# A change to a kernel

A Trainium2 kernel in raw Bass. Each change is traced through the code before it is run; then its result is given, and at the end why.

## The inputs

From the reference program:

~~~python
D_MODEL = 1024
BATCH = 1
SEQ = 256
DEPTH = 2
HEAD_DIM = 64
N_MIXERS = 4
N_HEADS = D_MODEL // (N_MIXERS * HEAD_DIM)
W_A = N_HEADS * HEAD_DIM
W_B = N_HEADS * HEAD_DIM
W_C = N_HEADS * HEAD_DIM
W_D = N_HEADS * HEAD_DIM
D_MIX = W_A + W_B + W_C + W_D
IN_COLS = 3 * W_A + 2 * W_B + 3 * W_C + 3 * W_D
MOBA_BLOCK = 256
MOBA_TOPK = 3
MOBA_Q_CHUNK = 32
SGU_CHUNK = 128
CONV_WIDTH = 3
DILATED_PATTERNS = ((128, 1), (512, 4), (2048, 16))
D_FF = 2816
N_EXPERTS = 8
TOP_K = 2
MOE_BLOCK = 256
N_DENSE = (DEPTH + 1) // 2
N_MOE = DEPTH // 2
RMS_EPS = 1e-6
LN_EPS = 1e-5
ATTN_SCALE = HEAD_DIM ** -0.5
kernel_name = 'hybrid_moba_sgu_conv_dilated_moe_block'
_drawn_inputs = setup_inputs
def setup_inputs(seed: int = 0) -> dict:
    key = jax.random.key(seed)
    ks = jax.random.split(key, 18)
    def nrm(k, shape, scale):
        return jax.random.normal(k, shape, jnp.float32) * scale
    return {
        'x': nrm(ks[0], (BATCH, SEQ, D_MODEL), 1.0),
        'g_mix': 1.0 + nrm(ks[1], (DEPTH, D_MODEL), 0.02),
        'w_in': nrm(ks[2], (DEPTH, D_MODEL, IN_COLS), D_MODEL ** -0.5),
        'sgu_ln_g': 1.0 + nrm(ks[3], (DEPTH, W_B), 0.02),
        'sgu_w': nrm(ks[4], (DEPTH, N_HEADS, SGU_CHUNK, SGU_CHUNK), SGU_CHUNK ** -0.5),
        'sgu_b': nrm(ks[5], (DEPTH, N_HEADS, SGU_CHUNK), 0.02),
        'conv_w': nrm(ks[6], (DEPTH, CONV_WIDTH, W_C), CONV_WIDTH ** -0.5),
        'w_out': nrm(ks[7], (DEPTH, D_MIX, D_MODEL), D_MIX ** -0.5),
        'g_ffn': 1.0 + nrm(ks[8], (DEPTH, D_MODEL), 0.02),
        'dense_w_gate': nrm(ks[9], (N_DENSE, D_MODEL, D_FF), D_MODEL ** -0.5),
        'dense_w_up': nrm(ks[10], (N_DENSE, D_MODEL, D_FF), D_MODEL ** -0.5),
        'dense_w_down': nrm(ks[11], (N_DENSE, D_FF, D_MODEL), D_FF ** -0.5),
        'router_w': nrm(ks[12], (N_MOE, D_MODEL, N_EXPERTS), D_MODEL ** -0.5),
        'moe_w_gate': nrm(ks[13], (N_MOE, N_EXPERTS, D_MODEL, D_FF), D_MODEL ** -0.5),
        'moe_w_up': nrm(ks[14], (N_MOE, N_EXPERTS, D_MODEL, D_FF), D_MODEL ** -0.5),
        'moe_w_down': nrm(ks[15], (N_MOE, N_EXPERTS, D_FF, D_MODEL), D_FF ** -0.5),
        'g_final': 1.0 + nrm(ks[16], (D_MODEL,), 0.02),
    }
def setup_inputs(seed=0):
    import zlib
    import numpy as np
    out = dict(_drawn_inputs(seed))
    spreads = {}
    factors = {'sgu_ln_g': 3.694, 'sgu_b': 3.52, 'g_final': 2.862}
    for name, (base, spread) in spreads.items():
        noise = np.random.default_rng([zlib.crc32(name.encode()), seed]).standard_normal(out[name].shape)
        drawn = base * np.exp(spread * noise) if base else spread * noise
        out[name] = __import__('jax').numpy.asarray(drawn.astype(out[name].dtype))
    for name, factor in factors.items():
        out[name] = (out[name] * factor).astype(out[name].dtype)
    return out
~~~

## The kernel

This version passes the check below. Parts that the changes do not touch are left out, as marked.

~~~python
from contextlib import ExitStack
import concourse.bass as bass
from concourse import mybir
P = 128
TOK = 256
T = TOK // P
D = 1024
KD = D // P
F = 2816
GC = F // 4
HC = GC // 2
UE = 4 * GC
NE = 8
H, DH = 4, 64
W = H * DH
RING = 3
FH = F // 2 // P
C_E, C_IOTA, C_MA, C_MD, C_U, C_ONE, C_CAUS, C_TIE = 0, 258, 386, 642, 898, 1026, 1154, 1282
C_ALL = C_TIE + 64
U_IN, U_OUT, U_DENSE, U_MOE = (0, 39), (11, 50), 15, 54
ORDER = (0, 1, 8, 9, 4, 3, 6, 7, 2, 10, 5)
DENSE = ([(w, 0, i) for i in range(4) for w in "gu"] + [("g", 1, 0), ("u", 1, 0), ("g", 1, 1), ("u", 1, 1),
         ("d", 0, 0), ("d", 0, 1), ("g", 1, 2), ("u", 1, 2), ("g", 1, 3), ("u", 1, 3), ("d", 0, 2), ("d", 0, 3)]
         + [("d", 1, i) for i in range(4)])
U_EXPERT = 24
FAR = 1000.0
T_USES = 8
PASS_USES = NE * T_USES
T_BANK = (4, 5) * 3 + (4, 5, 0, 1, 2, 3)
def flat_pieces(uu, quarters=11, total=4 * FH):
    q0, out = quarters * uu, []
    q, end = q0, min(q0 + quarters, total)
    while q < end:
        n = 2 if q % 2 == 0 and q + 1 < end else 1
        out.append(((q - q0) * 256, q // 4, (q % 4) // 2, (q % 2) * 256, 256 * n))
        q += n
    return out
def build(nc, x, g_mix, w_in, sgu_ln_g, sgu_w, sgu_b, conv_w, w_out, g_ffn, dense_w_gate, dense_w_up, dense_w_down,
          router_w, moe_w_gate, moe_w_up, moe_w_down, g_final, consts, out):
    f32, f32r, i32 = mybir.dt.float32, mybir.dt.float32r, mybir.dt.int32
    ALU, ACT, AX = mybir.AluOpType, mybir.ActivationFunctionType, mybir.AxisListType
    ctx = ExitStack()
    with ctx:
        def sb(name, shape, dt=f32, stack=ctx):
            return stack.enter_context(nc.sbuf_tensor(name, shape, dt))
        def sem(name):
            return ctx.enter_context(nc.semaphore(name))
        raw = sb("raw", [P, RING, UE])
        whi = sb("whi", [P, RING, UE], f32r)
        wlo = sb("wlo", [P, RING, UE], f32r)
        xs = sb("xs", [P, T, D])
        hThi = sb("hThi", [P, KD, TOK], f32r)
        hTlo = sb("hTlo", [P, KD, TOK], f32r)
# ... lines 54 to 88 left out
        sel = sb("sel", [P, T, P], f32r)
# ... lines 90 to 93 left out
        y_hi, y_lo = hThi[:, :, P:TOK], hTlo[:, :, P:TOK]
        aTf = z[:, 0, 0:KD * TOK].rearrange("p (k n) -> p k n", k=KD)
        ps = ctx.enter_context(nc.psum_tensor("ps", [P, 8, 512], f32))
# ... lines 97 to 99 left out
        raw_in = [sem(f"raw_in{i}") for i in range(RING + 1)]
        hi_ready, lo_ready = sem("hi_ready"), sem("lo_ready")
        unit_used = sem("unit_used")
        x_in = [sem("x_in0"), sem("x_in1")]
        e_in, cst_in, gain_in, wr_in = sem("e_in"), sem("cst_in"), sem("gain_in"), sem("wr_in")
        tri_ready = sem("tri_ready")
        mixc_in, sgw_in = sem("mixc_in"), sem("sgw_in")
# ... lines 107 to 120 left out
        h_split, hTf_ready, lg_filled, lg_ready = sem("h_split"), sem("hTf_ready"), sem("lg_filled"), sem("lg_ready")
# ... lines 122 to 125 left out
        t_filled = [sem("t_filled0"), sem("t_filled1")]
        t_freed = [sem("t_freed0"), sem("t_freed1")]
        a_hi = sem("a_hi")
        a_filled, a_freed = sem("a_filled"), sem("a_freed")
        g_filled, g_freed = sem("g_filled"), sem("g_freed")
        m_silu, m_mul, m_yhi, m_y = sem("m_silu"), sem("m_mul"), sem("m_yhi"), sem("m_y")
        c_filled, c_read = sem("c_filled"), sem("c_read")
# ... lines 133 to 137 left out
        def raw_slot(n):
            m = n - U_MOE
            s = m % (RING + 1) if m >= 0 else n % RING
            count = n // RING + 1 if m < 0 else m // (RING + 1) + 1 + (U_MOE // RING if s < RING else 0)
            return s, (raw[:, s, :] if s < RING else raw3[:]), count
        def tp_group(q, b):
            return (0, 2, 1, 3)[b] if q in (1, 4) else b
        def tp_bank(q, b):
            return (2 if q == 3 else 4) + tp_group(q, b)
        gather_bank = (2, 3, 0, 1)
        block = ctx.enter_context(nc.Block())
        x_t = x[0].rearrange("(t p) d -> p t d", p=P)
        out_t = out[0].rearrange("(t p) d -> p t d", p=P)
        def block_src(w, kh, g):
            return w.rearrange("(k p) n -> p k n", p=P)[:, 4 * kh:4 * kh + 4, g * GC:(g + 1) * GC]
        def blk(slot_ap):
            return slot_ap.rearrange("p (k n) -> p k n", k=4)
        @block.sync
        def _(sp):
            def load(n, src, off, block_unit=False):
                s, slot, _ = raw_slot(n)
                if n - U_MOE == RING:
                    sp.wait_ge(y_ready, 14)
                else:
                    sp.wait_ge(lo_ready, off + (n - (RING if n - U_MOE < RING else RING + 1) + 1))
                sp.dma_start(blk(slot) if block_unit else slot, src).then_inc(raw_in[s], 16)
            def gain_load(src, q):
                if q:
                    sp.wait_ge(xg_ready, 4 * q)
                sp.dma_start(gain[:], src.partition_broadcast(P)).then_inc(gain_in, 16)
            def column_load(n, w, rows, c0, width):
                v = w.rearrange("(k p) n -> p k n" if rows == KD else "(p k) n -> p k n", p=P)[:, :, c0:c0 + width]
                s = n % RING
                if n >= RING:
                    sp.wait_ge(lo_ready, n - RING + 1)
                dst = raw[:, s, 0:rows * width].rearrange("p (k n) -> p k n", k=rows)
                sp.dma_start(dst, v).then_inc(raw_in[s], 16)
            def mixer_constants(l):
                if l:
                    sp.wait_ge(y_ready, l * 7)
                sp.dma_start(convb[:], conv_w[l].partition_broadcast(P)).then_inc(mixc_in, 16)
                sp.dma_start(lngb[:], sgu_ln_g[l].partition_broadcast(P)).then_inc(mixc_in, 16)
                sp.dma_start(sgb[:], sgu_b[l].rearrange("g t -> t g"), allow_slow_non_contiguous=True).then_inc(mixc_in, 16)
            def mixer_sgu(l):
                sp.dma_start(sgw[:], sgu_w[l].rearrange("g t s -> t g s")).then_inc(sgw_in, 16)
            def w_in_loads(l, a, b):
                for i in range(a, b):
                    column_load(U_IN[l] + i, w_in[l], KD, ORDER[i] * W, W)
            def w_out_loads(l):
                for i in range(4):
                    column_load(U_OUT[l] + i, w_out[l], KD, i * 256, 256)
            sp.dma_start(cst[:, 0:C_IOTA], consts[:, 0:C_IOTA]).then_inc(e_in, 16)
            gain_load(g_mix[0], 0)
            for half in range(2):
                cols = slice(half * D // 2, (half + 1) * D // 2)
                sp.dma_start(xs[:, :, cols], x_t[:, :, cols]).then_inc(x_in[half], 16)
            w_in_loads(0, 0, 2)
            sp.dma_start(cst[:, C_IOTA:C_ALL], consts[:, C_IOTA:C_ALL]).then_inc(cst_in, 16)
            w_in_loads(0, 2, 3)
            mixer_sgu(0)
# ... lines 198 to 217 left out
            def one(e):
                return slice(e, e + 1) if isinstance(e, int) else bass.ds(e, 1)
# ... lines 220 to 242 left out
            sp.wait_ge(out_done, 16 * T)
        @block.scalar
        def _(act):
            def split(n, off=0, rounds=0):
                s, (rs, slot, count) = n % RING, raw_slot(n)
                act.wait_ge(raw_in[rs], 16 * count + rounds * 16)
                if n >= RING:
                    act.wait_ge(unit_used, off + (n - RING + 1))
                nc.scalar.activation(whi[:, s, :], slot, ACT.Copy).then_inc(hi_ready, 1)
            def split_w(n, width):
                s = n % RING
                act.wait_ge(raw_in[s], 16 * (n // RING + 1))
                if n >= RING:
                    act.wait_ge(unit_used, n - RING + 1)
                nc.scalar.activation(whi[:, s, 0:width], raw[:, s, 0:width], ACT.Copy).then_inc(hi_ready, 1)
            def hi_part(q, b):
                act.wait_ge(tp_filled, 4 * q + b + 1)
                g = tp_group(q, b)
                nc.scalar.activation(hThi[:, 2 * g:2 * g + 2, :],
                                     ps[:, tp_bank(q, b), :].rearrange("p (k n) -> p k n", k=2), ACT.Copy).then_inc(tp_hi, 1)
            def root_table():
                act.wait_ge(warm, 1)
                nc.scalar.activation(small[:, 31:32], small[:, 30:31], ACT.Sqrt).then_inc(act_step, 1)
            def squares(q, piece, cols):
                for t in range(T):
                    if q or piece or t:
                        act.wait_ge(ss_ready, 4 * q + 2 * piece + t)
                    c = 32 * piece + t
                    nc.scalar.activation(yb[:, cols], xs[:, t, cols], ACT.Square, accum_out=small[:, c:c + 1]).then_inc(ss_ready, 1)
            def root(q):
                act.wait_ge(v_ready, q + 1)
                nc.scalar.activation(small[:, 4:6], small[:, 2:4], ACT.Sqrt).then_inc(sd_ready, 1)
            def norm(q, tq, done, count, left, first=0, part=hi_part):
                root_table()
                act.wait_ge(done, count - 1)
                squares(q, 0, slice(0, 3 * D // 4))
                if left:
                    act.wait_ge(unit_used, left)
                for b in range(first, 3):
                    part(tq, b)
                act.wait_ge(done, count)
                squares(q, 1, slice(3 * D // 4, D))
                part(tq, 3)
                root(q)
            def aTf_part(q, b):
                act.wait_ge(tp_filled, 4 * q + b + 1)
                nc.scalar.activation(aTf[:, 2 * b:2 * b + 2, :],
                                     ps[:, tp_bank(q, b), :].rearrange("p (k n) -> p k n", k=2), ACT.Copy).then_inc(hTf_ready, 1)
# ... lines 291 to 359 left out
                            nc.scalar.activation(acts[half][:, t, g * HC:(g + 1) * HC], ps[:, t, 0:HC], ACT.Silu,
                                                 scale=small[:, 6 + t:7 + t]).then_inc(d_silu, 1)
            root_table()
            for b in range(4):
                hi_part(0, b)
            for n in range(2):
                split_w(n, KD * 256)
            squares(0, 0, slice(0, 3 * D // 4))
            squares(0, 1, slice(3 * D // 4, D))
            root(0)
# ... lines 370 to 384 left out
            def gather_copy(count, part):
                act.wait_ge(g_filled, count)
                dst = (hThi, hTlo)[part // 2][:, 4 * (part % 2):4 * (part % 2) + 4, 0:P]
                nc.scalar.activation(dst, ps[:, gather_bank[part], :].rearrange("p (k n) -> p k n", k=4),
                                     ACT.Copy).then_inc(g_freed, 1)
            def expert(base, off, rounds, uses, use_off, k, k0, last):
                use = uses
                for i in range(5, 29):
                    if i % 4 == 1 and i < 20:
                        g = (i - 5) // 4
                        act.wait_ge(unit_used, off + (base + 4 * g + 2))
                        nc.scalar.activation(
                            act_b[:, g * GC:(g + 1) * GC].rearrange("p (h n) -> p h n", h=2),
                            ps[:, 0:2, 0:HC], ACT.Silu).then_inc(m_silu, 1)
                    if not (last and i >= U_EXPERT):
                        split(base + i, off, rounds)
                    if i == 7:
                        for t in range(T):
                            b = use % 2
                            act.wait_ge(t_filled[b], use_off + (use // 2 + 1))
                            nc.scalar.activation(selT[:, t, :], ps[:, 6 + b, 0:P], ACT.Copy).then_inc(t_freed[b], 1)
                            use += 1
                    for j in {12: (0,), 13: (1,), 14: (2,), 19: (3,), 20: (4, 5)}.get(i, ()):
                        half, jj = divmod(j, 3)
                        m = min(4, FH - 4 * jj)
                        if j in (3, 4):
                            bank = j - 3
                            act.wait_ge(a_filled, k * 2 + (2 * k0 + j - 2))
                        else:
                            bank = 6 + use % 2
                            act.wait_ge(t_filled[use % 2], use_off + (use // 2 + 1))
                            use += 1
                        c0 = (half * FH + 4 * jj) * P
                        nc.scalar.activation(aThi[:, c0:c0 + m * P], ps[:, bank, 0:m * P], ACT.Copy).then_inc(a_hi, 1)
                    if not last and 22 <= i < 26:
                        gather_copy(k * 4 + (4 * k0 + i - 17), i - 22)
                    if i == 26:
                        act.wait_ge(unit_used, off + (base + U_EXPERT))
                        nc.scalar.activation(y_hi, ps[:, 4:6, :].rearrange("p b (k n) -> p (b k) n", n=P), ACT.Copy).then_inc(m_yhi, 1)
            def experts(p):
                base, uses = U_MOE + p * NE * U_EXPERT, p * PASS_USES
                if p:
                    for i in range(3):
                        split(base + i)
                for k in range(4):
                    gather_copy(4 * NE * p + k + 1, k)
                for i in range(3, 5):
                    split(base + i)
                with act.Fori(0, NE - 1) as e:
                    nc.scalar.activation(small[:, 31:32], small[:, 30:31], ACT.Silu).then_inc(act_step, 1)
                    expert(base, e * U_EXPERT, e * (U_EXPERT // (RING + 1)), uses, e * (T_USES // 2), e, NE * p, False)
                e = NE - 1
                expert(base + e * U_EXPERT, 0, 0, uses + e * T_USES, 0, e, NE * p, True)
# ... lines 438 to 454 left out
        def _(dve):
            steps = [0]
            def link(ins):
                steps[0] += 1
                ins.then_inc(dve_step, 1)
                dve.wait_ge(dve_step, steps[0])
            def split(n, off=0, width=UE):
                s, (_, slot, _) = n % RING, raw_slot(n)
                dve.wait_ge(hi_ready, off + (n + 1))
                nc.vector.tensor_tensor(wlo[:, s, 0:width], slot[:, 0:width], whi[:, s, 0:width].bitcast(f32),
                                        ALU.subtract).then_inc(lo_ready, 1)
            def inverse_root(v, sd, r, t1, step, done=None):
                step(nc.vector.reciprocal(r, sd))
                step(nc.vector.tensor_tensor(t1, r, r, ALU.mult))
                step(nc.vector.scalar_tensor_tensor(t1, t1, -0.5, v, ALU.mult, ALU.mult))
                last = nc.vector.scalar_tensor_tensor(r, t1, 1.5, r, ALU.add, ALU.mult)
                if done is None:
                    step(last)
                else:
                    last.then_inc(done, 1)
            def gained(q, xg, b):
                if b == 0:
                    dve.wait_ge(gain_in, 16 * (q + 1))
                if q == 0:
                    dve.wait_ge(x_in[b // 2], 16)
                sl = slice(b * 256, (b + 1) * 256)
                nc.vector.tensor_tensor(xg[:, :, sl], xs[:, :, sl], gain[:, sl].unsqueeze(1).to_broadcast([P, T, 256]),
                                        ALU.mult).then_inc(xg_ready, 1)
            def norm(q, tq):
                if tq is not None:
                    for b in range(4):
                        lo_part(tq, b)
                if q == 0:
                    for n in range(2):
                        split(n, width=KD * 256)
                dve.wait_ge(ss_ready, 4 * q + 4)
                link(nc.vector.tensor_tensor(small[:, 2:4], small[:, 0:2], small[:, 32:34], ALU.add))
                nc.vector.tensor_scalar(small[:, 2:4], small[:, 2:4], 1.0 / D, 1e-6, ALU.mult, ALU.add).then_inc(v_ready, 1)
                dve.wait_ge(sd_ready, q + 1)
                inverse_root(small[:, 2:4], small[:, 4:6], small[:, 6:8], small[:, 12:14], link, rs_ready)
            def lo_part(q, b):
                dve.wait_ge(tp_hi, 4 * q + b + 1)
                g = tp_group(q, b)
                nc.vector.tensor_tensor(hTlo[:, 2 * g:2 * g + 2, :],
                                        ps[:, tp_bank(q, b), :].rearrange("p (k n) -> p k n", k=2),
                                        hThi[:, 2 * g:2 * g + 2, :].bitcast(f32),
                                        ALU.subtract).then_inc(tp_lo, 1)
            def heads(ap):
                return ap.unsqueeze(2).to_broadcast([P, H, DH])
            def per_head(ap):
                return ap.rearrange("p (h c) -> p h c", h=H)
# ... lines 506 to 508 left out
                def tap(j):
                    return convb[:, j:j + 1, :].to_broadcast([P, T, W])
# ... lines 511 to 615 left out
                            dve.wait_ge(d_added, 4 + g + 1)
                            gained(2, ymix, g)
            nc.vector.memset(small[:, 30:31], 1.0).then_inc(warm, 1)
            for b in range(4):
                gained(0, ymix, b)
            norm(0, 0)
            split(2, width=KD * 256)
# ... lines 623 to 656 left out
            def select(e):
                for t in range(T):
                    nc.vector.tensor_scalar(sel[:, t, :], iota, slot[:, t, bass.ds(e, 1)], None,
                                            ALU.is_equal).then_inc(sel_ready, 1)
# ... lines 661 to 672 left out
            def a_lo(j, use, seen):
                half, jj = divmod(j, 3)
                m = min(4, FH - 4 * jj)
                bank, done = (j - 3, a_freed) if j in (3, 4) else (6 + use % 2, t_freed[use % 2])
                dve.wait_ge(a_hi, seen)
                c0 = (half * FH + 4 * jj) * P
                nc.vector.tensor_tensor(aTlo[:, c0:c0 + m * P], ps[:, bank, 0:m * P],
                                        aThi[:, c0:c0 + m * P].bitcast(f32), ALU.subtract).then_inc(done, 1)
            def combine_add(bank, part, e, done):
                t, half = divmod(part, 2)
                xpart = xs[:, t, half * 512:(half + 1) * 512]
                nc.vector.scalar_tensor_tensor(xpart, ps[:, bank, :], gate[:, t, bass.ds(e, 1)], xpart,
                                               ALU.mult, ALU.add).then_inc(done, 1)
            def expert(base, off, uses, use_off, e, k, k0, last):
                use = uses
                for i in range(5, 29):
                    if i in (6, 10, 14, 18):
                        g = (i - 6) // 4
                        dve.wait_ge(m_silu, k * 4 + (4 * k0 + g + 1))
                        dve.wait_ge(unit_used, off + (base + 4 * g + 4))
                        a = act_b[:, g * GC:(g + 1) * GC].rearrange("p (h n) -> p h n", h=2)
                        nc.vector.tensor_tensor(a, ps[:, 2:4, 0:HC], a, ALU.mult).then_inc(m_mul, 1)
                    if not (last and i >= U_EXPERT):
                        split(base + i, off)
                    if i == 5:
                        use += 2
                    for j in {12: (0,), 13: (1,), 14: (2,), 19: (3,), 20: (4, 5)}.get(i, ()):
                        a_lo(j, use, k * 6 + (6 * k0 + j + 1))
                        use += j not in (3, 4)
                    if i == 15 and not last:
                        select(e + 1)
                    if i == 26:
                        dve.wait_ge(m_yhi, k + (k0 + 1))
                        nc.vector.tensor_tensor(y_lo, ps[:, 4:6, :].rearrange("p b (k n) -> p (b k) n", n=P), y_hi.bitcast(f32),
                                                ALU.subtract).then_inc(m_y, 1)
                    if i == 27:
                        for part in range(2):
                            dve.wait_ge(t_filled[use % 2], use_off + (use // 2 + 1))
                            combine_add(6 + use % 2, part, e, t_freed[use % 2])
                            use += 1
                    if i == 28:
                        for part in (2, 3):
                            dve.wait_ge(c_filled, k * 2 + (2 * k0 + part - 1))
                            combine_add(2 + part, part, e, c_read)
            def experts(p):
                base, uses = U_MOE + p * NE * U_EXPERT, p * PASS_USES
                if p:
                    select(0)
                for i in range(0 if p else 2, 3):
                    split(base + i)
                for i in range(3, 5):
                    split(base + i)
                with dve.Fori(0, NE - 1) as e:
                    expert(base, e * U_EXPERT, uses, e * (T_USES // 2), e, e, NE * p, False)
                e = NE - 1
                expert(base + e * U_EXPERT, 0, uses + e * T_USES, 0, e, e, NE * p, True)
# ... lines 729 to 745 left out
            def flink(ins):
                last_step[0] += 1
                ins.then_inc(f_step, 1)
                dve.wait_ge(f_step, last_step[0])
# ... lines 750 to 759 left out
        def _(pe):
            def mm(out_ap, lhsT, rhs, start, stop):
                return nc.tensor.matmul(out_ap, lhsT, rhs, start=start, stop=stop)
            def keep_clock(n):
                for _ in range(n):
                    mm(ps[:, 3, 0:HC], whi[:, U_MOE % RING, 0:P], whi[:, U_MOE % RING, 0:HC], True, True)
            def block_unit(n, kh, banks, tiles, off=0):
                s = n % RING
                pe.wait_ge(lo_ready, off + (n + 1))
                for k in range(4):
                    kk = 4 * kh + k
                    first, lastk = kk == 0, kk == KD - 1
                    for t in range(tiles):
                        xh, xl = (h[:, kk, t * P:(t + 1) * P] for h in (hThi, hTlo))
                        for lhsT, w, st, en in ((xh, whi, first, False), (xh, wlo, False, False), (xl, whi, False, lastk)):
                            for h in range(2):
                                c0 = k * GC + h * HC
                                ins = mm(ps[:, banks[t] + h, 0:HC], lhsT, w[:, s, c0:c0 + HC], st, en)
                ins.then_inc(unit_used, 1)
            def flat_unit(n, pieces, hi, lo, banks, tiles, is_first, is_last, off=0):
                s = n % RING
                pe.wait_ge(lo_ready, off + (n + 1))
                for c in sorted({pc[1] for pc in pieces}):
                    row = [pc for pc in pieces if pc[1] == c]
                    for t in range(tiles):
                        for lhsT, w, part in ((hi(c, t), whi, 0), (hi(c, t), wlo, 1), (lo(c, t), whi, 2)):
                            for o, _, half, col, wd in row:
                                ins = mm(ps[:, banks[t] + half, col:col + wd], lhsT, w[:, s, o:o + wd],
                                         is_first(c) and part == 0, is_last(c) and part == 2)
                ins.then_inc(unit_used, 1)
# ... lines 790 to 800 left out
            def parts_of(q):
                def wait(t, j):
                    if t == 0 and j % 2 == 0:
                        pe.wait_ge(tp_lo, 4 * q + j // 2 + 1)
                return wait
            def x_hi(k, t):
                return hThi[:, k, t * P:(t + 1) * P]
            def x_lo(k, t):
                return hTlo[:, k, t * P:(t + 1) * P]
            def transposes(q, b, rows):
                for k in range(2):
                    for t in range(T):
                        c0 = (2 * tp_group(q, b) + k) * P
                        ins = nc.tensor.transpose(ps[:, tp_bank(q, b), (k * T + t) * P:(k * T + t + 1) * P],
                                                  rows[:, t, c0:c0 + P], ident)
                ins.then_inc(tp_filled, 1)
            def x_transposes(q, norm_q, b, rows):
                pe.wait_ge(xg_ready, 4 * norm_q + b + 1)
                transposes(q, b, rows)
            def route(b):
                pe.wait_ge(hTf_ready, b + 1)
                for t in range(T):
                    for k in (2 * b, 2 * b + 1):
                        ins = mm(ps[:, t, 0:NE], aTf[:, k, t * P:(t + 1) * P], wr[:, k, :], k == 0, k == KD - 1)
                return ins
            def mixer(l):
                def y_transposes(b):
                    pe.wait_ge(y_ready, 7 * l + (2, 3, 5, 7)[b])
                    transposes(3 * l + 1, b, ymix)
# ... lines 830 to 849 left out
                def spatial_columns():
                    pe.wait_ge(sgw_masked, l + 1)
                    for g in range(H):
                        ins = nc.tensor.transpose(ps[:, 2, g * P:(g + 1) * P], sgm[:, g, :], ident)
                    ins.then_inc(sgT_filled, 1)
# ... lines 855 to 987 left out
            def room(use, use_off):
                if use >= 2:
                    pe.wait_ge(t_freed[use % 2], use_off + use // 2)
            def read(use, use_off):
                pe.wait_ge(t_freed[use % 2], use_off + (use // 2 + 1))
            def gather(part):
                h = (hhi, hlo)[part // 2]
                for k in range(4):
                    for t in range(T):
                        ins = mm(ps[:, gather_bank[part], k * P:(k + 1) * P], h[:, t, (4 * (part % 2) + k) * P:(4 * (part % 2) + k + 1) * P], sel[:, t, :],
                                 t == 0, t == 1)
                ins.then_inc(g_filled, 1)
            def combine(bank, part, done):
                t, half = divmod(part, 2)
                for y, first in ((y_hi, True), (y_lo, False)):
                    ins = mm(ps[:, bank, :], selT[:, t, :], y[:, 4 * half:4 * half + 4, :], first, not first)
                ins.then_inc(done, 1)
            def a_columns(j, use, use_off):
                half, jj = divmod(j, 3)
                if j in (3, 4):
                    bank, done = j - 3, a_filled
                else:
                    bank, done = 6 + use % 2, t_filled[use % 2]
                    room(use, use_off)
                a = act_b[:, half * FH * P:(half + 1) * FH * P]
                for c in range(min(4, FH - 4 * jj)):
                    ins = nc.tensor.transpose(ps[:, bank, c * P:(c + 1) * P], a[:, 4 * jj + c::FH], ident)
                ins.then_inc(done, 1)
            def moe_unit(i, base, off, uses, use_off):
                n = base + i
                if i % U_EXPERT < 16:
                    j = i % U_EXPERT
                    b0 = (0, 2)[(j % 4) // 2]
                    block_unit(n, j % 2, (b0,), 1, off)
                else:
                    half, uu = divmod(i - 16, 4)
                    flat_unit(n, flat_pieces(uu), lambda c, t: aThi[:, (half * FH + c) * P:(half * FH + c + 1) * P],
                              lambda c, t: aTlo[:, (half * FH + c) * P:(half * FH + c + 1) * P], (4,), 1,
                              lambda c: half == 0 and c == 0, lambda c: half == 1 and c == FH - 1, off)
            def expert(base, off, uses, use_off, k, k0, last):
                use = uses
                for i in range(2, 24 if last else 26):
                    g = (i // 4) % 6
                    if i % 4 == 0 and (i < 16 or i == 24):
                        pe.wait_ge(m_silu, k * 4 + (4 * k0 + (g if i < 16 else 4)))
                    if i in (6, 10, 14):
                        pe.wait_ge(m_mul, k * 4 + (4 * k0 + g))
                    if i == 16:
                        for j in range(3):
                            read(uses + 2 + j, use_off)
                    if i == 20:
                        pe.wait_ge(a_freed, k * 2 + (2 * k0 + 2))
                        read(uses + 5, use_off)
                    if i == 24:
                        pe.wait_ge(g_freed, k * 4 + (4 * k0 + 8))
                    moe_unit(i, base, off, uses, use_off)
                    if i == 4:
                        for t in range(T):
                            room(use, use_off)
                            nc.tensor.transpose(ps[:, 6 + use % 2, 0:P], sel[:, t, :].bitcast(f32), ident).then_inc(t_filled[use % 2], 1)
                            use += 1
                    if i == 9:
                        pe.wait_ge(m_mul, k * 4 + (4 * k0 + 2))
                    if i == 16:
                        pe.wait_ge(m_mul, k * 4 + (4 * k0 + 4))
                    for j in {9: (0,), 10: (1,), 11: (2,), 16: (3,), 17: (4, 5)}.get(i, ()):
                        a_columns(j, use, use_off)
                        use += j not in (3, 4)
                    if not last and 19 <= i < 23:
                        if i == 19:
                            pe.wait_ge(sel_ready, k * 2 + (2 * k0 + 4))
                        if i == 21:
                            pe.wait_ge(a_freed, k * 2 + (2 * k0 + 2))
                        gather(i - 19)
                    if i == 25 or (last and i == 23):
                        pe.wait_ge(m_y, k + (k0 + 1))
                        for part in range(2):
                            room(use, use_off)
                            combine(6 + use % 2, part, t_filled[use % 2])
                            use += 1
                        for part in (2, 3):
                            combine(2 + part, part, c_filled)
            def experts(p):
                base, uses = U_MOE + p * NE * U_EXPERT, p * PASS_USES
                pe.wait_ge(sel_ready, 2 * NE * p + 2)
                for k in range(4):
                    if k == 2 and not p:
                        pe.wait_ge(h_split, 4)
                    gather(k)
                pe.wait_ge(g_freed, 4 * NE * p + 4)
                for i in range(2):
                    moe_unit(i, base, 0, 0, 0)
                with pe.Fori(0, NE - 1) as e:
                    expert(base, e * U_EXPERT, uses, e * (T_USES // 2), e, NE * p, False)
                e = NE - 1
                expert(base + e * U_EXPERT, 0, uses + e * T_USES, 0, e, NE * p, True)
# ... lines 1084 to 1088 left out
_INS = ['x', 'g_mix', 'w_in', 'sgu_ln_g', 'sgu_w', 'sgu_b', 'conv_w', 'w_out', 'g_ffn', 'dense_w_gate', 'dense_w_up',
        'dense_w_down', 'router_w', 'moe_w_gate', 'moe_w_up', 'moe_w_down', 'g_final']
_OUTS = [((1, 256, 1024), 'float32')]
# ... lines 1092 to 1108 left out
def kernel(**inputs):
# ... lines 1110 to 1115 left out
    for name, a in [(n, inputs[n]) for n in _INS] + [('consts', _constants(_np))]:
        a = _np.ascontiguousarray(a)
        arrays[f"in_{name}_dram"] = a
        args.append(nc.dram_tensor(f"in_{name}_dram", a.shape, _mybir.dt.from_np(a.dtype), kind="ExternalInput").ap())
    for i, (shape, dtype) in enumerate(_OUTS):
        dt = _mybir.dt.from_np(_np.dtype(dtype))
        args.append(nc.dram_tensor(f"out_{i}_dram", shape, dt, kind="ExternalOutput").ap())
# ... lines 1123 to 1126 left out
~~~

## The check

Each version is built for the chip and then run in the instruction-level simulator with its race detector on. The run must end, and the outputs must be finite and agree with the reference within bounds. A version can fail by a data race, a semaphore race, a deadlock, NaN or inf, wrong values, a read of memory that it has not written, or a refusal by the build. The simulator fills memory that was never written with NaN and refuses most reads of bytes that still belong to an earlier tile. The race detector takes semaphore waits and drains, with what follows from them, as order. Queue order serves between TensorE's matmuls and transposes, except in the row-tile case below; on another engine it does not order a compute instruction's write after an earlier compute instruction's read, whatever the distance. It also counts as data races, when nothing orders them, two engines on one PSUM bank and 32-partition quadrant, reads included; two matmuls from different row tiles of one tiling mode into one bank and quadrant; and two Pool instructions in which different Q7 cores both read or both write the same 16 partitions, the cores being counted from each operand's start partition. A wait on an engine's compute instruction covers its earlier compute instructions. Most reads of SBUF or PSUM bytes last written under another tensor's name are refused, padding included.

## Change 1, to the kernel above

~~~diff
--- before.py
+++ after.py
@@ -24,6 +24,7 @@
          + [("d", 1, i) for i in range(4)])
 U_EXPERT = 24
 FAR = 1000.0
+LAST_PART = 7 * 256
 T_USES = 8
 PASS_USES = NE * T_USES
 T_BANK = (4, 5) * 3 + (4, 5, 0, 1, 2, 3)
@@ -100,6 +101,7 @@
         raw_in = [sem(f"raw_in{i}") for i in range(RING + 1)]
         hi_ready, lo_ready = sem("hi_ready"), sem("lo_ready")
         unit_used = sem("unit_used")
+        last_hi, last_lo = sem("last_hi"), sem("last_lo")
         x_in = [sem("x_in0"), sem("x_in1")]
         e_in, cst_in, gain_in, wr_in = sem("e_in"), sem("cst_in"), sem("gain_in"), sem("wr_in")
         tri_ready = sem("tri_ready")
@@ -144,7 +146,6 @@
             return (0, 2, 1, 3)[b] if q in (1, 4) else b
         def tp_bank(q, b):
             return (2 if q == 3 else 4) + tp_group(q, b)
-        gather_bank = (2, 3, 0, 1)
         block = ctx.enter_context(nc.Block())
         x_t = x[0].rearrange("(t p) d -> p t d", p=P)
         out_t = out[0].rearrange("(t p) d -> p t d", p=P)
@@ -187,11 +188,12 @@
                 for i in range(4):
                     column_load(U_OUT[l] + i, w_out[l], KD, i * 256, 256)
             sp.dma_start(cst[:, 0:C_IOTA], consts[:, 0:C_IOTA]).then_inc(e_in, 16)
+            w_in_loads(0, 0, 1)
             gain_load(g_mix[0], 0)
             for half in range(2):
                 cols = slice(half * D // 2, (half + 1) * D // 2)
                 sp.dma_start(xs[:, :, cols], x_t[:, :, cols]).then_inc(x_in[half], 16)
-            w_in_loads(0, 0, 2)
+            w_in_loads(0, 1, 2)
             sp.dma_start(cst[:, C_IOTA:C_ALL], consts[:, C_IOTA:C_ALL]).then_inc(cst_in, 16)
             w_in_loads(0, 2, 3)
             mixer_sgu(0)
@@ -243,12 +245,14 @@
             sp.wait_ge(out_done, 16 * T)
         @block.scalar
         def _(act):
-            def split(n, off=0, rounds=0):
+            def split(n, off=0, rounds=0, first_part=0):
                 s, (rs, slot, count) = n % RING, raw_slot(n)
                 act.wait_ge(raw_in[rs], 16 * count + rounds * 16)
                 if n >= RING:
                     act.wait_ge(unit_used, off + (n - RING + 1))
-                nc.scalar.activation(whi[:, s, :], slot, ACT.Copy).then_inc(hi_ready, 1)
+                if first_part:
+                    nc.scalar.activation(whi[:, s, 0:first_part], slot[:, 0:first_part], ACT.Copy).then_inc(last_hi, 1)
+                nc.scalar.activation(whi[:, s, first_part:], slot[:, first_part:], ACT.Copy).then_inc(hi_ready, 1)
             def split_w(n, width):
                 s = n % RING
                 act.wait_ge(raw_in[s], 16 * (n // RING + 1))
@@ -360,10 +364,10 @@
                             nc.scalar.activation(acts[half][:, t, g * HC:(g + 1) * HC], ps[:, t, 0:HC], ACT.Silu,
                                                  scale=small[:, 6 + t:7 + t]).then_inc(d_silu, 1)
             root_table()
+            split_w(0, KD * 256)
             for b in range(4):
                 hi_part(0, b)
-            for n in range(2):
-                split_w(n, KD * 256)
+            split_w(1, KD * 256)
             squares(0, 0, slice(0, 3 * D // 4))
             squares(0, 1, slice(3 * D // 4, D))
             root(0)
@@ -385,7 +389,7 @@
             def gather_copy(count, part):
                 act.wait_ge(g_filled, count)
                 dst = (hThi, hTlo)[part // 2][:, 4 * (part % 2):4 * (part % 2) + 4, 0:P]
-                nc.scalar.activation(dst, ps[:, gather_bank[part], :].rearrange("p (k n) -> p k n", k=4),
+                nc.scalar.activation(dst, ps[:, part, :].rearrange("p (k n) -> p k n", k=4),
                                      ACT.Copy).then_inc(g_freed, 1)
             def expert(base, off, rounds, uses, use_off, k, k0, last):
                 use = uses
@@ -397,7 +401,7 @@
                             act_b[:, g * GC:(g + 1) * GC].rearrange("p (h n) -> p h n", h=2),
                             ps[:, 0:2, 0:HC], ACT.Silu).then_inc(m_silu, 1)
                     if not (last and i >= U_EXPERT):
-                        split(base + i, off, rounds)
+                        split(base + i, off, rounds, LAST_PART if last and i == U_EXPERT - 1 else 0)
                     if i == 7:
                         for t in range(T):
                             b = use % 2
@@ -408,7 +412,7 @@
                         half, jj = divmod(j, 3)
                         m = min(4, FH - 4 * jj)
                         if j in (3, 4):
-                            bank = j - 3
+                            bank = j - 1
                             act.wait_ge(a_filled, k * 2 + (2 * k0 + j - 2))
                         else:
                             bank = 6 + use % 2
@@ -420,7 +424,9 @@
                         gather_copy(k * 4 + (4 * k0 + i - 17), i - 22)
                     if i == 26:
                         act.wait_ge(unit_used, off + (base + U_EXPERT))
-                        nc.scalar.activation(y_hi, ps[:, 4:6, :].rearrange("p b (k n) -> p (b k) n", n=P), ACT.Copy).then_inc(m_yhi, 1)
+                        for half in range(2):
+                            nc.scalar.activation(y_hi[:, 4 * half:4 * half + 4, :],
+                                                 ps[:, 4 + half, :].rearrange("p (k n) -> p k n", n=P), ACT.Copy).then_inc(m_yhi, 1)
             def experts(p):
                 base, uses = U_MOE + p * NE * U_EXPERT, p * PASS_USES
                 if p:
@@ -458,10 +464,10 @@
                 steps[0] += 1
                 ins.then_inc(dve_step, 1)
                 dve.wait_ge(dve_step, steps[0])
-            def split(n, off=0, width=UE):
+            def split(n, off=0, width=UE, start=0):
                 s, (_, slot, _) = n % RING, raw_slot(n)
                 dve.wait_ge(hi_ready, off + (n + 1))
-                nc.vector.tensor_tensor(wlo[:, s, 0:width], slot[:, 0:width], whi[:, s, 0:width].bitcast(f32),
+                nc.vector.tensor_tensor(wlo[:, s, start:width], slot[:, start:width], whi[:, s, start:width].bitcast(f32),
                                         ALU.subtract).then_inc(lo_ready, 1)
             def inverse_root(v, sd, r, t1, step, done=None):
                 step(nc.vector.reciprocal(r, sd))
@@ -485,8 +491,7 @@
                     for b in range(4):
                         lo_part(tq, b)
                 if q == 0:
-                    for n in range(2):
-                        split(n, width=KD * 256)
+                    split(1, width=KD * 256)
                 dve.wait_ge(ss_ready, 4 * q + 4)
                 link(nc.vector.tensor_tensor(small[:, 2:4], small[:, 0:2], small[:, 32:34], ALU.add))
                 nc.vector.tensor_scalar(small[:, 2:4], small[:, 2:4], 1.0 / D, 1e-6, ALU.mult, ALU.add).then_inc(v_ready, 1)
@@ -616,6 +621,7 @@
                             dve.wait_ge(d_added, 4 + g + 1)
                             gained(2, ymix, g)
             nc.vector.memset(small[:, 30:31], 1.0).then_inc(warm, 1)
+            split(0, width=KD * 256)
             for b in range(4):
                 gained(0, ymix, b)
             norm(0, 0)
@@ -673,26 +679,40 @@
             def a_lo(j, use, seen):
                 half, jj = divmod(j, 3)
                 m = min(4, FH - 4 * jj)
-                bank, done = (j - 3, a_freed) if j in (3, 4) else (6 + use % 2, t_freed[use % 2])
+                bank, done = (j - 1, a_freed) if j in (3, 4) else (6 + use % 2, t_freed[use % 2])
                 dve.wait_ge(a_hi, seen)
                 c0 = (half * FH + 4 * jj) * P
                 nc.vector.tensor_tensor(aTlo[:, c0:c0 + m * P], ps[:, bank, 0:m * P],
                                         aThi[:, c0:c0 + m * P].bitcast(f32), ALU.subtract).then_inc(done, 1)
-            def combine_add(bank, part, e, done):
-                t, half = divmod(part, 2)
+            def combine_add(bank, t, half, e, done):
                 xpart = xs[:, t, half * 512:(half + 1) * 512]
                 nc.vector.scalar_tensor_tensor(xpart, ps[:, bank, :], gate[:, t, bass.ds(e, 1)], xpart,
                                                ALU.mult, ALU.add).then_inc(done, 1)
             def expert(base, off, uses, use_off, e, k, k0, last):
                 use = uses
+                def own_rows(half):
+                    u = uses + 6 + half
+                    dve.wait_ge(t_filled[u % 2], use_off + (u // 2 + 1))
+                    combine_add(6 + u % 2, 0, half, e, t_freed[u % 2])
+                    dve.wait_ge(c_filled, k * 2 + (2 * k0 + half + 1))
+                    combine_add(4 + half, 1, half, e, c_read)
                 for i in range(5, 29):
+                    if i == 28:
+                        own_rows(1)
                     if i in (6, 10, 14, 18):
                         g = (i - 6) // 4
                         dve.wait_ge(m_silu, k * 4 + (4 * k0 + g + 1))
                         dve.wait_ge(unit_used, off + (base + 4 * g + 4))
                         a = act_b[:, g * GC:(g + 1) * GC].rearrange("p (h n) -> p h n", h=2)
                         nc.vector.tensor_tensor(a, ps[:, 2:4, 0:HC], a, ALU.mult).then_inc(m_mul, 1)
-                    if not (last and i >= U_EXPERT):
+                    if last and i == U_EXPERT - 1:
+                        s, (_, slot, _) = (base + i) % RING, raw_slot(base + i)
+                        first = slice(0, LAST_PART)
+                        dve.wait_ge(last_hi, k0 // NE + 1)
+                        nc.vector.tensor_tensor(wlo[:, s, first], slot[:, first], whi[:, s, first].bitcast(f32),
+                                                ALU.subtract).then_inc(last_lo, 1)
+                        split(base + i, off, start=LAST_PART)
+                    elif not (last and i >= U_EXPERT):
                         split(base + i, off)
                     if i == 5:
                         use += 2
@@ -702,18 +722,13 @@
                     if i == 15 and not last:
                         select(e + 1)
                     if i == 26:
-                        dve.wait_ge(m_yhi, k + (k0 + 1))
-                        nc.vector.tensor_tensor(y_lo, ps[:, 4:6, :].rearrange("p b (k n) -> p (b k) n", n=P), y_hi.bitcast(f32),
-                                                ALU.subtract).then_inc(m_y, 1)
+                        for half in range(2):
+                            dve.wait_ge(m_yhi, k * 2 + (2 * k0 + half + 1))
+                            quarter = slice(4 * half, 4 * half + 4)
+                            nc.vector.tensor_tensor(y_lo[:, quarter, :], ps[:, 4 + half, :].rearrange("p (k n) -> p k n", n=P),
+                                                    y_hi[:, quarter, :].bitcast(f32), ALU.subtract).then_inc(m_y, 1)
                     if i == 27:
-                        for part in range(2):
-                            dve.wait_ge(t_filled[use % 2], use_off + (use // 2 + 1))
-                            combine_add(6 + use % 2, part, e, t_freed[use % 2])
-                            use += 1
-                    if i == 28:
-                        for part in (2, 3):
-                            dve.wait_ge(c_filled, k * 2 + (2 * k0 + part - 1))
-                            combine_add(2 + part, part, e, c_read)
+                        own_rows(0)
             def experts(p):
                 base, uses = U_MOE + p * NE * U_EXPERT, p * PASS_USES
                 if p:
@@ -763,24 +778,39 @@
             def keep_clock(n):
                 for _ in range(n):
                     mm(ps[:, 3, 0:HC], whi[:, U_MOE % RING, 0:P], whi[:, U_MOE % RING, 0:HC], True, True)
-            def block_unit(n, kh, banks, tiles, off=0):
+            def block_unit(n, kh, bank, off=0):
                 s = n % RING
                 pe.wait_ge(lo_ready, off + (n + 1))
                 for k in range(4):
                     kk = 4 * kh + k
-                    first, lastk = kk == 0, kk == KD - 1
-                    for t in range(tiles):
-                        xh, xl = (h[:, kk, t * P:(t + 1) * P] for h in (hThi, hTlo))
-                        for lhsT, w, st, en in ((xh, whi, first, False), (xh, wlo, False, False), (xl, whi, False, lastk)):
-                            for h in range(2):
-                                c0 = k * GC + h * HC
-                                ins = mm(ps[:, banks[t] + h, 0:HC], lhsT, w[:, s, c0:c0 + HC], st, en)
+                    xh, xl = (h[:, kk, 0:P] for h in (hThi, hTlo))
+                    for lhsT, w, st, en in ((xh, whi, kk == 0, False), (xh, wlo, False, False), (xl, whi, False, kk == KD - 1)):
+                        for h in range(2):
+                            c0 = k * GC + h * HC
+                            ins = mm(ps[:, bank + h, 0:HC], lhsT, w[:, s, c0:c0 + HC], st, en)
                 ins.then_inc(unit_used, 1)
-            def flat_unit(n, pieces, hi, lo, banks, tiles, is_first, is_last, off=0):
+            def first_block_unit(n, lo_parts):
                 s = n % RING
-                pe.wait_ge(lo_ready, off + (n + 1))
+                pe.wait_ge(lo_ready, n + 1)
+                for w in (whi, wlo, None):
+                    if w is None:
+                        lo_parts()
+                    for k in range(4):
+                        for h in range(2):
+                            c0 = k * GC + h * HC
+                            lhsT, wt = (hTlo, whi) if w is None else (hThi, w)
+                            ins = mm(ps[:, h, 0:HC], lhsT[:, k, 0:P], wt[:, s, c0:c0 + HC], w is whi and k == 0, False)
+                ins.then_inc(unit_used, 1)
+            def flat_unit(n, pieces, hi, lo, banks, tiles, is_first, is_last, off=0, passes=None):
+                s = n % RING
+                if passes is None:
+                    pe.wait_ge(lo_ready, off + (n + 1))
+                else:
+                    pe.wait_ge(last_lo, passes)
                 for c in sorted({pc[1] for pc in pieces}):
                     row = [pc for pc in pieces if pc[1] == c]
+                    if passes is not None and row[0][0] == LAST_PART:
+                        pe.wait_ge(lo_ready, off + (n + 1))
                     for t in range(tiles):
                         for lhsT, w, part in ((hi(c, t), whi, 0), (hi(c, t), wlo, 1), (lo(c, t), whi, 2)):
                             for o, _, half, col, wd in row:
@@ -994,18 +1024,17 @@
                 h = (hhi, hlo)[part // 2]
                 for k in range(4):
                     for t in range(T):
-                        ins = mm(ps[:, gather_bank[part], k * P:(k + 1) * P], h[:, t, (4 * (part % 2) + k) * P:(4 * (part % 2) + k + 1) * P], sel[:, t, :],
+                        ins = mm(ps[:, part, k * P:(k + 1) * P], h[:, t, (4 * (part % 2) + k) * P:(4 * (part % 2) + k + 1) * P], sel[:, t, :],
                                  t == 0, t == 1)
                 ins.then_inc(g_filled, 1)
-            def combine(bank, part, done):
-                t, half = divmod(part, 2)
+            def combine(bank, t, half, done):
                 for y, first in ((y_hi, True), (y_lo, False)):
                     ins = mm(ps[:, bank, :], selT[:, t, :], y[:, 4 * half:4 * half + 4, :], first, not first)
                 ins.then_inc(done, 1)
             def a_columns(j, use, use_off):
                 half, jj = divmod(j, 3)
                 if j in (3, 4):
-                    bank, done = j - 3, a_filled
+                    bank, done = j - 1, a_filled
                 else:
                     bank, done = 6 + use % 2, t_filled[use % 2]
                     room(use, use_off)
@@ -1013,17 +1042,16 @@
                 for c in range(min(4, FH - 4 * jj)):
                     ins = nc.tensor.transpose(ps[:, bank, c * P:(c + 1) * P], a[:, 4 * jj + c::FH], ident)
                 ins.then_inc(done, 1)
-            def moe_unit(i, base, off, uses, use_off):
+            def moe_unit(i, base, off, passes=None):
                 n = base + i
                 if i % U_EXPERT < 16:
                     j = i % U_EXPERT
-                    b0 = (0, 2)[(j % 4) // 2]
-                    block_unit(n, j % 2, (b0,), 1, off)
+                    block_unit(n, j % 2, (0, 2)[(j % 4) // 2], off)
                 else:
                     half, uu = divmod(i - 16, 4)
                     flat_unit(n, flat_pieces(uu), lambda c, t: aThi[:, (half * FH + c) * P:(half * FH + c + 1) * P],
                               lambda c, t: aTlo[:, (half * FH + c) * P:(half * FH + c + 1) * P], (4,), 1,
-                              lambda c: half == 0 and c == 0, lambda c: half == 1 and c == FH - 1, off)
+                              lambda c: half == 0 and c == 0, lambda c: half == 1 and c == FH - 1, off, passes)
             def expert(base, off, uses, use_off, k, k0, last):
                 use = uses
                 for i in range(2, 24 if last else 26):
@@ -1040,7 +1068,7 @@
                         read(uses + 5, use_off)
                     if i == 24:
                         pe.wait_ge(g_freed, k * 4 + (4 * k0 + 8))
-                    moe_unit(i, base, off, uses, use_off)
+                    moe_unit(i, base, off, k0 // NE + 1 if last and i == U_EXPERT - 1 else None)
                     if i == 4:
                         for t in range(T):
                             room(use, use_off)
@@ -1060,23 +1088,25 @@
                             pe.wait_ge(a_freed, k * 2 + (2 * k0 + 2))
                         gather(i - 19)
                     if i == 25 or (last and i == 23):
-                        pe.wait_ge(m_y, k + (k0 + 1))
-                        for part in range(2):
+                        for half in range(2):
+                            pe.wait_ge(m_y, k * 2 + (2 * k0 + half + 1))
                             room(use, use_off)
-                            combine(6 + use % 2, part, t_filled[use % 2])
+                            combine(6 + use % 2, 0, half, t_filled[use % 2])
                             use += 1
-                        for part in (2, 3):
-                            combine(2 + part, part, c_filled)
+                            combine(4 + half, 1, half, c_filled)
             def experts(p):
                 base, uses = U_MOE + p * NE * U_EXPERT, p * PASS_USES
                 pe.wait_ge(sel_ready, 2 * NE * p + 2)
-                for k in range(4):
-                    if k == 2 and not p:
-                        pe.wait_ge(h_split, 4)
-                    gather(k)
-                pe.wait_ge(g_freed, 4 * NE * p + 4)
-                for i in range(2):
-                    moe_unit(i, base, 0, 0, 0)
+                def gather_parts(two):
+                    for k in two:
+                        gather(k)
+                    pe.wait_ge(g_freed, 4 * NE * p + two[1] + 1)
+                def lo_parts():
+                    pe.wait_ge(h_split, 4)
+                    gather_parts((2, 3))
+                gather_parts((0, 1))
+                first_block_unit(base, lo_parts)
+                moe_unit(1, base, 0)
                 with pe.Fori(0, NE - 1) as e:
                     expert(base, e * U_EXPERT, uses, e * (T_USES // 2), e, NE * p, False)
                 e = NE - 1
~~~

### Trace

1. Hunks in order.
 - `LAST_PART = 1792`; new semaphores `last_hi`, `last_lo`; `gather_bank` removed.
 - SP: w_in unit 0 loads before gain and x.
 - ACT: `split` gains `first_part`; `split_w(0)` moves before the `hi_part`s; gather copies read bank `part`; j=3,4 read banks 2,3; `y_hi` is written in two halves, with `m_yhi` +2 per expert.
 - DVE: `split` gains `start`; unit 0 is split before `gained`; a_lo j=3,4 uses banks 2,3; `own_rows`; unit 23 of the last expert is split in two; `y_lo` in halves, `m_y` +2.
 - PE: narrower `block_unit`; new `first_block_unit`; `flat_unit` gains `passes`; gather banks 0..3; combine order by half; new prologue in `experts`.

2. Startup. ACT runs `root_table()` (needs `warm`, DVE's first instruction), then `split_w(0, ...)`, which waits `raw_in[0]` >= 16. That load has no wait because n=0 < RING. DVE waits `hi_ready` >= 1 after the memset, then does `gained`. PE transposes need `xg_ready`, and ACT's `hi_part` needs PE. The chain DMA, ACT, DVE, PE, ACT has no cycle. `split(1)` waits `hi_ready` >= 2, posted after the `hi_part`s; DVE's `lo_part`s before it need only `tp_hi`. `lo_ready` stays in unit order 0, 1, 2.

3. Does anything rely on `lo_ready` >= 1 implying `tp_lo`? `parts_of` waits `tp_lo` explicitly (4q + j//2 + 1). Its use in the column units is left out, so no failure can be shown.

4. Does the narrowed `block_unit` break `dense`? Dense's PE body is left out. Its visible ACT read is `ps[:, t, 0:HC]`, one bank per token tile, whereas the old helper wrote `banks[t] + h`. That layout does not fit, while `flat_unit` keeps `banks, tiles`. No visible caller breaks.

5. Prologue, p=0. PE waits `sel_ready` 2, then gathers parts 0,1 into banks 0,1. The routing logits used banks 0,1; selection follows from them. PE waits `g_freed` 2, so hThi k=0..7 exist. `first_block_unit(54)` waits `lo_ready` 55 and runs whi and wlo over k=0..3 into banks 0,1, starting only at `w is whi and k == 0`, once per bank. Then `lo_parts` waits `h_split` 4, gathers into banks 2,3 and waits `g_freed` 4; the hTlo x whi matmuls finish. Starts in banks 2,3 cannot clear bits of 0,1: the Trainium skill limits a first matmul's clearing to its own bank. Unit 1 covers k=4..7 without a start and adds.

6. Can this stall? ACT does gather copies 1..4 before splits 3,4. Copy 3 needs PE past unit 0's whi/wlo work, which needs only `lo_ready` base+1. For p=0, DVE's experts start at split 2, so splits 0,1 came earlier. For p=1 ACT splits 0..2 first and DVE follows. No cycle. Counts for p=1: 32+2 and 32+4 match `4 * NE * p + two[1] + 1`.

7. Banks inside an expert. Gate units use 0,1; up units 2,3. At i=16 PE waits `m_mul` 4k+4 before `a_columns(3)` writes bank 2, so DVE's last `ps[:, 2:4, ...]` read is done; j=4 at i=17 writes bank 3. ACT reads each after `a_filled`, DVE after `a_hi`. Gathers at i=19,20 write banks 0,1, whose last reader is ACT's fourth Silu, covered through DVE's `m_silu` wait and `m_mul`. Gathers at i=21,22 write 2,3 behind `a_freed` 2k+2. Unit 24 writes bank 0 behind `g_freed` 4k+8.

8. Halved y. ACT copies bank 4, `m_yhi` 2k+1, then bank 5. DVE subtracts bank 4 at `m_yhi` 2k+1 while ACT reads bank 5: different banks. PE waits `m_y` 2k+1, writes bank 6 and then bank 4, whose two readers are finished; it reads only y blocks 0..3 while blocks 4..7 are being written. The second half repeats with 7 and 5. For expert 3 the waits are 7 and 8; for the last, 15 and 16. All match two increments per expert.

9. `own_rows`. PE uses are 0,1 (selT), 2,3,4,5 (j=0,1,2,5), 6,7 (combine). `u = uses + 6 + half` gives banks 6,7 and `t_filled[0]`, `t_filled[1]` >= use_off+4. `c_filled` 2k+1, 2k+2 follows PE order. Every bank read was written by the matching `combine`.

10. In the loop with p=0 `room` does not wait for uses 0,1. Can the next expert's selT transpose hit bank 7 while DVE still reads it? Unit 4 of the next expert waits `lo_ready` for split 28. `own_rows(1)` stands at the head of i=28, before that split, so a wait on the split covers the earlier reads of banks 7 and 5; bank 6 is covered by i=27. This closes it.

11. Does putting `own_rows(1)` before split 28 deadlock? It needs PE's second combine, after unit 25 and `m_y` 2k+2. Unit 25 needs split 25, and `m_y` comes at DVE i=26. ACT's `y_hi` at i=26 needs unit 23, and ACT's split 26 needs that too. Nothing there needs split 28.

12. xs additions. Each expert updates four distinct rectangles. The next expert's same rectangle is gated by PE work that waited on a later DVE split, so the previous write has completed.

13. Last unit. `flat_pieces(3)` has q=33..43: offsets 0,256 for c=8; 768,1280 for c=9; 1792,2304 for c=10. The boundary is exactly 1792, and UE = 2816. ACT posts `last_hi`, then `hi_ready`. DVE waits `last_hi` p+1, writes wlo 0:1792, posts `last_lo`, then splits 1792:2816. PE waits `last_lo` p+1 for c=8,9 and `lo_ready` at c=10. The whi bytes are ordered through DVE. Reuse of whi/wlo is guarded by ACT's `unit_used` wait before both parts, and DVE inherits it through `last_hi`.

14. The local `slot` in DVE's `expert` does not shadow the one in `select`, which is a separate function. m=191 gives raw slot 3, `raw3[:]`, sliced in the free dimension; whole-slot `0:` slices are ordinary. Raw reuse waits on `lo_ready`, after both DVE reads. All operands are fp32-sized on ACT/DVE, and PSUM is not given to Pool or DMA.

15. The order of xs completion changed from (t0,h0),(t0,h1),(t1,h0),(t1,h1) to t-interleaved. Would a final reader that starts on t=0 one `c_read` before the total now race with (t0,h1)? The final norm's waits are left out. The full `c_read` total, or the last `t_freed[1]`, would still cover t=0. This remains open without a visible fault.

16. Weighing. Counts, banks and slots agree in every printed place. The riskiest new access is the bank 7 read in `own_rows(1)` against the next selT transpose, closed by `if i == 28: own_rows(1)` standing before `split(base + i, off)`. The remaining risk lies in the unseen tail and in unseen callers. The forecast is a pass.

Verdict before the run: it passes the check (chance of passing: 84 in 100).

### Result

The version passed the check.

## Why change 1 passed

A near version failed with a data race:

~~~text
PsumBankConflict: PSUM bank conflict (core 0): PE WRITE(ps) and the earlier DVE READ(ps) both use PSUM bank 7, partitions 0-31, and nothing orders them: the earlier instruction is DVE instruction #318 and engine PE is only synchronized with DVE instructions through #317.
[cut]
~~~

From that version to this one:

~~~diff
--- before.py
+++ after.py
@@ -691,5 +691,13 @@
             def expert(base, off, uses, use_off, e, k, k0, last):
                 use = uses
+                def own_rows(half):
+                    u = uses + 6 + half
+                    dve.wait_ge(t_filled[u % 2], use_off + (u // 2 + 1))
+                    combine_add(6 + u % 2, 0, half, e, t_freed[u % 2])
+                    dve.wait_ge(c_filled, k * 2 + (2 * k0 + half + 1))
+                    combine_add(4 + half, 1, half, e, c_read)
                 for i in range(5, 29):
+                    if i == 28:
+                        own_rows(1)
                     if i in (6, 10, 14, 18):
                         g = (i - 6) // 4
@@ -720,11 +728,6 @@
                             nc.vector.tensor_tensor(y_lo[:, quarter, :], ps[:, 4 + half, :].rearrange("p (k n) -> p k n", n=P),
                                                     y_hi[:, quarter, :].bitcast(f32), ALU.subtract).then_inc(m_y, 1)
-                    if i in (27, 28):
-                        half = i - 27
-                        dve.wait_ge(t_filled[use % 2], use_off + (use // 2 + 1))
-                        combine_add(6 + use % 2, 0, half, e, t_freed[use % 2])
-                        use += 1
-                        dve.wait_ge(c_filled, k * 2 + (2 * k0 + half + 1))
-                        combine_add(4 + half, 1, half, e, c_read)
+                    if i == 27:
+                        own_rows(0)
             def experts(p):
                 base, uses = U_MOE + p * NE * U_EXPERT, p * PASS_USES
~~~

The riskiest place is the turnover between experts in the p=0 loop. There `uses` is 0, so `if use >= 2:` in `room` skips the `t_freed` wait for uses 0 and 1. Nothing on `t_freed` holds back the next expert's second selT transpose into bank 7. PE's only cover is unit 4's `pe.wait_ge(lo_ready, off + (n + 1))`, which is met by DVE's split 28 of the previous expert (24 + 4).

In the passing version `own_rows(1)` runs at the head of i=28, before `split(base + i, off)`. The check states that a wait on an engine's compute instruction covers its earlier compute instructions, so bank 7's read is ordered. `own_rows(0)` at i=27 covers bank 6 likewise.

The near version put the half-1 add under `if i in (27, 28):`, after split 28. The message says PE is synchronized through #317 while #318 reads bank 7. Likely #317 is split 28, #318 is that `combine_add`, and the PE write is the selT transpose. The kernel before the change was protected because parts 0 and 1, banks 6 and 7, were both added at i=27.

The deciding rule comes from the check and the message. The Trainium skill adds that a TensorE write against a VectorE read in one bank and quadrant is a hardware error. The chip itself was not run.

The trace in hindsight. The forecast was right. Step 10 decided it: the skipped `room` wait, unit 4's wait on split 28, and `own_rows(1)` ahead of that split. Step 11 rightly found no cycle from that placement.

Step 9 is false for the last expert: "`t_filled[0]`, `t_filled[1]` >= use_off+4". With `uses` 56 and `use_off` 0 at p=0, u is 62 and 63, so the wait value is 32; 4 holds only in the p=0 loop.

Steps 3, 4 and 15 rested on left-out lines. Step 4's claim about dense was an inference from one visible read. The pass settles these three for the simulator only.

To carry over. When a PSUM read moves on its engine's queue, find the later instruction whose semaphore the bank's next writer waits on, and check that the read still stands before it, above all where a slot-free wait such as `room` is skipped for the first uses.
